# A change to a kernel

A Trainium2 kernel in raw Bass. Each change is traced through the code before it is run; then its result is given, and at the end why.

## The inputs

From the reference program:

~~~python
D_MODEL = 2048
BATCH = 1
SEQ = 256
DEPTH = 1
MIX_WIDTH = D_MODEL
RWKV_WIDTH = MIX_WIDTH // 2
RWKV_HEAD = 64
RWKV_HEADS = RWKV_WIDTH // RWKV_HEAD
DECAY_LORA = 64
AAA_LORA = 64
GATE_LORA = 160
RWKV_LN_EPS = 64e-5
ATT_WIDTH = MIX_WIDTH - RWKV_WIDTH
ATT_HEAD = 128
ATT_HEADS = ATT_WIDTH // ATT_HEAD
ATT_KV_HEADS = 2
IDX_HEADS = 16
IDX_HEAD = 64
TOPK_MAX = 256
Q_BLOCK = 128
ROPE_THETA = 500000.0
N_MEM = 256
CROSS_HEADS = 4
CROSS_HEAD = 128
D_FF = 4 * D_MODEL
NORM_EPS = 1e-5
RWKV_SPLITS = (RWKV_WIDTH, RWKV_WIDTH, RWKV_WIDTH, DECAY_LORA, AAA_LORA, GATE_LORA)
ATT_SPLITS = (ATT_WIDTH, ATT_KV_HEADS * ATT_HEAD, ATT_KV_HEADS * ATT_HEAD,
              IDX_HEADS * IDX_HEAD, IDX_HEAD, IDX_HEADS)
RWKV_COLS = sum(RWKV_SPLITS)
ATT_COLS = sum(ATT_SPLITS)
IN_COLS = RWKV_COLS + ATT_COLS
GRID_W = 64
CTX_LEN = 256
N_MIXERS = 3
N_MOD = 6
EPS = 1e-6
NEG_INF = -1e30
D_FF_2 = 5632
FFN_CONV = 3
CHUNK = 128
A_WIDTH = 2 * D_MODEL
A_GROUPS = 16
NA_HEADS = 16
def setup_inputs(seed=0):
    out = dict(first_inputs(seed))
    for name, value in second_inputs(seed + 1).items():
        if name != "x":
            out[name + "_2"] = value
    return out
def setup_inputs(seed=0):
    import zlib
    import numpy as np
    out = dict(_drawn_inputs(seed))
    spreads = {}
    factors = {'a0': 3.11,
     'k_k': 3.615,
     'lnx_w': 5.928,
     'lnx_b': 6.297,
     'norm_cross': 8.0,
     'norm_mem': 8.0,
     'norm_mlp': 7.546,
     'ffn_conv_b_2': 5.219}
    for name, (base, spread) in spreads.items():
        noise = np.random.default_rng([zlib.crc32(name.encode()), seed]).standard_normal(out[name].shape)
        drawn = base * np.exp(spread * noise) if base else spread * noise
        out[name] = jnp.asarray(drawn.astype(out[name].dtype))
    for name, factor in factors.items():
        out[name] = (out[name] * factor).astype(out[name].dtype)
    return out
~~~

## The kernel

This version passes the check below. Parts that the changes do not touch are left out, as marked.

~~~python
from contextlib import ExitStack
import numpy as np
import concourse.bass as bass
from concourse import mybir
F32 = mybir.dt.float32
F32R = mybir.dt.float32r
I32 = mybir.dt.int32
U8 = mybir.dt.uint8
ALU = mybir.AluOpType
ACT = mybir.ActivationFunctionType
AX_X = mybir.AxisListType.X
P = 128
# ... lines 13 to 64 left out
def make_mixers(nc, at, sem, A, K, e):
    proj, par, col, one, ps, ident, act_in = (e[x] for x in "proj par col one ps ident act_in".split())
# ... lines 67 to 86 left out
    def temps(name, shape, early, early_stride, late, late_stride):
        first, rest = lane(name + "_", shape, early, early_stride), lane(name, shape, late, late_stride)
# ... lines 89 to 113 left out
    blk = at("blk", [P, 2, P], O3 + 4 * K + 512)
# ... lines 115 to 174 left out
    def loads(act):
        act.dma_start(blk[:, :, :], A["const"][:, C_BLK1:C_BLK1 + 2, :]).then_inc(mk_in, 16)
# ... lines 177 to 832 left out
                masked(i + 1, 1)
            inverse(i)
            if more:
                first(i + 1)
            normed(i)
        low_part(3)
        for k in range(8):
            if k < 4:
                maxima(k + 4)
            if 1 <= k < 5:
                reciprocal(k + 3)
            if k == 6:
                split_first(0, 0)
            HA.wait(dve, 0, 0, f"h{k}")
            hd_(f"lo{k}", dve.tensor_tensor(act_in[:, 8 + k, T:2 * T], ps[:, 4 * (k % 2), 0:T],
                                            act_in[:, 8 + k, 0:T].bitcast(F32), ALU.subtract))
    lora_in = lambda q: proj[:, T_LORA + q, 1:TW]
    rows = lambda c: slice(CH * c, CH * c + CH)
    def norm_k_t(pe, i):
        for g in lanes:
            PA.wait(pe, g, i, "kq")
            if i:
                CA.wait(pe, g, i - 1, "zw")
            for b in range(2):
                ins = pe.matmul(sums_of(i, g)[:, 2 * b:2 * b + 2], kq[i][g][:, b * P:(b + 1) * P], blk[:, 0, 0:P:CH],
                         start=True, stop=True)
            PT.done(ins, g, "kn")
    def lora_t(pe, i):
        for g in lanes:
            if i > 1:
                YD.wait(pe, g, i - 2, "yn")
        for g in lanes:
            n, o = 2 * i + g, slice(g * T, (g + 1) * T)
            for k in range(2):
                r = rows(k)
                ins = pe.matmul(bank(i, k, "wa")[:, o], lwa(n, k)[r, :], lora_in(0)[r, :], start=True, stop=True)
            PT.done(ins, g, "wa")
    def gate_t(pe, i):
        for g in lanes:
            n = 2 * i + g
            if i:
                PD.wait(pe, g, i, "km")
            pe.matmul(bank(i, g, "g")[:, T:2 * T], lwa(n, 2), lora_in(1), start=True, stop=False)
            PT.done(pe.matmul(bank(i, g, "g")[:, T:2 * T], lwa(n, 3), lora_in(2), start=False, stop=True), g, "g")
    def spread(pe, out, x):
        for b in range(2):
            for hd in range(2):
                ins = pe.matmul(out[rows(hd), b * P:(b + 1) * P], x[:, 2 * b + hd:2 * b + hd + 1].to_broadcast([P, CH]), ident[:, :],
                         start=True, stop=True)
        return ins
    def spread_k_t(pe, i):
        for g in lanes:
            PD.wait(pe, g, i, "kv")
            if i:
                PA.wait(pe, g, i, "gg")
            PT.done(spread(pe, bank(i, g, "rb")[:, 0:T], rk[2 * (i % 2) + g][:, 4:8]), g, "rb")
    def bonus_t(pe, i):
        for g in lanes:
            PD.wait(pe, g, i, "bp")
            for z in lanes:
                PA.wait(pe, z, i, "aa")
            PT.done(pe.matmul(bank(i, g, "bs")[:, 0:T], blk[:, 0, :], bp[i][g][:, :], start=True, stop=True), g, "bs")
    def turn_t(pe, i, which=lanes):
        for g in which:
            q = 2 * (i % 2) + g
            if i:
                CA.wait(pe, g, i - 1, "y1")
                CD.wait(pe, g, i - 1, "n2")
            PD.wait(pe, g, i, "rt")
            for w, x in enumerate((ar[q], bk[q])):
                for b in range(2):
                    pe.transpose(bank(i, g, "tr")[:, (2 * w + b) * P:(2 * w + b + 1) * P], x[:, 0, b * P:(b + 1) * P],
                                 ident[:, :])
            for b in range(2):
                pe.transpose(bank(i, g, "tv")[:, b * P:(b + 1) * P], bk[q][:, 1, b * P:(b + 1) * P], ident[:, :])
                ins = pe.transpose(bank(i, g, "tv")[:, T + b * P:T + (b + 1) * P],
                                   tiles(2 * i + g)[2][:, b * P:(b + 1) * P], ident[:, :])
            PT.done(ins, g, "tr")
    def tensor(pe):
        mm = pe.matmul
# ... lines 913 to 918 stand in the diff
                PA.wait(pe, g, i, "tc")
# ... lines 920 to 925 stand in the diff
                    c = 2 * b + cc
                    o = (2 * w + b) * P
                    ins = mm(ps[rows(cc), 4 * g + 2 + hd, o:o + P], bk[q][rows(hd), w, CH * c:CH * c + CH],
                             av[rows(hd), c ^ 1:5 + c:4 + c - (c ^ 1), :], start=True, stop=True)
                CT.done(ins, g, "ll")
        def first(i):
            for g in lanes:
                q = 2 * (i % 2) + g
                if i:
                    YD.wait(pe, g, i - 1, "ve")
                av = ar[q].rearrange("p a (c t) -> p (a c) t", t=CH)
                for turned, b, hd, cc in quads:
                    c = 2 * b + cc
                    o = P * turned + CH // 2 * b
                    n_, t_ = av[rows(hd), c ^ 1, :], bk[q][rows(hd), 0, CH * c:CH * c + CH]
                    ins = mm(ps[rows(cc ^ turned), 4 * g + hd, o:o + CH // 2], t_ if turned else n_,
                             n_[:, 1:CH:2] if turned else t_[:, 0:CH:2], start=True, stop=True)
# ... lines 943 to 948 stand in the diff
                        ins = mm(ps[rows(1 - cc), 4 * g + 2, u * CH:(u + 1) * CH], lm[g][rows(cc), hd, 2 + b, 0:CH],
                                 tm[i][g][rows(cc), 2, b, CH * hd:CH * hd + CH], start=True, stop=True)
                CT.done(ins, g, "w")
        def product(i, lv):
            for g in lanes:
                CD.wait(pe, g, i, "t0" if lv == 1 else f"x{lv - 1}")
                for u, (hd, b) in enumerate(four):
                    for cc in range(2):
                        ins = mm(ps[rows(1 - cc), 4 * g, u * HC:(u + 1) * HC], lm[g][rows(cc), hd, b, 0:CH],
                                 half_of(xx[g][rows(cc), 0, u, :], lv, 0), start=True, stop=True)
                CT.done(ins, g, f"p{lv}")
        def doubled(i, lv):
            for g in lanes:
                CA.wait(pe, g, i, f"c{lv}")
                if lv > 1:
                    CD.wait(pe, g, i, f"z{lv - 1}")
                for u in range(4):
                    for cc in range(2):
                        k, f = rows(cc), rows(1 - cc)
                        if lv < 5:
                            mm(ps[k, 4 * g, T + u * HC:T + (u + 1) * HC], xx[g][f, 1, u, :], half_of(pp[g][f, u, :], lv, 0),
                               start=True, stop=True)
                        ins = mm(ps[f, 4 * g + 1, u * HC:(u + 1) * HC], pp[g][f, u, :], half_of(xx[g][f, 1, u, :], lv, 1),
                                 start=True, stop=True)
                CT.done(ins, g, f"q{lv}")
        def applied(i):
            for g in lanes:
                CD.wait(pe, g, i, "x5")
                CA.wait(pe, g, i, "zw")
                for u, (hd, b) in enumerate(four):
                    for cc in range(2):
                        f = rows(1 - cc)
                        ins = mm(ps[rows(cc), 4 * g, u * P:(u + 1) * P], xx[g][f, 1, u, :], aw[i][g][f, hd, b, :], start=True, stop=True)
                CT.done(ins, g, "au")
            for g in lanes:
                CA.wait(pe, g, i, "ac")
                if i < 3:
                    PD.wait(pe, g, i + 1, "bo")
                else:
                    HD.wait(pe, 0, 0, f"sm{2 + g}")
                for b in range(2):
                    o, y = slice(b * CH, b * CH + CH), slice(P + b * CH, P + b * CH + CH)
                    for step in range(3):
                        for hd in range(2):
                            for cc in range(2):
                                k, f, n = rows(cc), rows(hd), 4 * g + 1 + cc
                                if step == 0:
                                    mm(ps[f, n, o], pa[g][k, hd, b, 0:CH], lm[g][k, hd, b, CH:P], start=True, stop=True)
                                elif step == 1:
                                    mm(ps[f, n, y], pa[g][k, hd, b, CH:P], lm[g][k, hd, b, CH:P], start=True, stop=False)
                                else:
                                    ins = mm(ps[f, n, y], tm[i][g][k, 2, b, CH * hd:CH * hd + CH], lm[g][k, hd, 2 + b, CH:P],
                                             start=False, stop=True)
                CT.done(ins, g, "ry")
            for g in lanes:
                for step, c, hd in [(0, 1, 0), (0, 2, 0), (0, 1, 1), (0, 2, 1)] + [
                        (step, c, hd) for cs_ in ((0, 1), (2,)) for step in (1, 2) for hd in range(2) for c in cs_]:
                    o, b, f = rows(c % 2), c // 2, rows(hd)
                    bank, n_at = 4 * g + (0 if c == 1 else 3), (1, 1, 2)[c] * CH
                    if step == 0:
                        mm(ps[f, bank, 0:CH], pa[g][o, hd, b, 0:CH], tm[i][g][o, 0, b, f], start=True, stop=True)
                    elif step == 1:
                        mm(ps[f, bank, n_at:n_at + CH], tm[i][g][o, 0, b, f], pa[g][o, hd, b, CH:P], start=True, stop=False)
                    else:
                        ins = mm(ps[f, bank, n_at:n_at + CH], tm[i][g][o, 1, b, f], tm[i][g][o, 2, b, f], start=False, stop=True)
                CT.done(ins, g, "mn")
            for c in (1, 2):
                if c == 2 and i < 3:
                    turn_t(pe, i + 1, (0,))
                for g in lanes:
                    CD.wait(pe, g, i, "n2" if c == 1 else "s2")
                    if c == 1:
                        CA.wait(pe, g, i, "y1")
                    for hd in range(2):
                        f = rows(hd)
                        s = nn[g][f, 0, :] if c == 1 else st[g][f, 0, :]
                        ins = mm(ps[f, 4 * g + 1, CH * (c - 1):CH * c], mt[g][f, c - 1, :], s, start=True, stop=True)
                    CT.done(ins, g, f"s{c}")
            for g in lanes:
                CD.wait(pe, g, i, "s3")
                for hd in range(2):
                    f = rows(hd)
                    for c in range(1, 4):
                        s = nn[g][f, 0, :] if c == 1 else st[g][f, c - 2, :]
                        ins = mm(ps[f, 4 * g, CH * c:CH * c + CH], s, r2[g][f, CH * c:CH * c + CH], start=True, stop=True)
                CT.done(ins, g, "yy")
        def mean(i):
            for g in lanes:
                YD.wait(pe, g, i, "yd")
                YT.done(mm(ps[:, 4 * g, 0:T], blk[:, 1, :], y1[g][:, :], start=True, stop=True), g, "mu")
        def variance(i):
            for g in lanes:
                YA.wait(pe, g, i, "yq")
                for b in range(2):
                    ins = mm(ps[:, 4 * g, T + 2 * b:T + 2 * b + 2], yq[g][:, b * P:(b + 1) * P], blk[:, 1, 0:P:CH],
# ... lines 1044 to 1049 left out
        def scores(k):
            if k < 2:
                CA.wait(pe, k, 3, "zw")
            elif k < 4:
# ... lines 1054 to 1057 left out
            for b in range(2):
                ins = mm(ps[:, (2, 6, 3, 7)[k % 4], b * P:b * P + P * (b + 1)], proj[:, T_Q + k, 1 + b * P:1 + (b + 1) * P],
# ... lines 1060 to 1135 left out
def schedule(loop, iters, lens, split, evac, primed=0, ahead=None, aside=None, tail_first=False, early=None, first=None, firsts=3):
    S, R = sum(lens), RING + 1
# ... lines 1138 to 1145 left out
    def body(i, last):
        for p in range(R, S + R):
# ... lines 1148 to 1150 left out
            elif not last:
                split(i + 1, p - S)
            elif ahead and p - S < RING and not tail_first:
# ... lines 1154 to 1192 left out
        self.n0, self.g0, self.lens, self.iters, self.S = n0, g0, lens, iters, sum(lens)
# ... lines 1194 to 1203 left out
def build(nc, A, out):
# ... lines 1205 to 1276 left out
    ps = ctx.enter_context(nc.psum_tensor("ps", [P, 8, 512], F32))
# ... lines 1278 to 1508 left out
    def _(sp):
# ... lines 1510 to 1560 left out
    def _(pool):
# ... lines 1562 to 1600 left out
    def _(act):
# ... lines 1602 to 1884 left out
    def _(dve):
# ... lines 1886 to 1955 left out
        def prepare(nm, src, gain, shift=None, chunks=range(DC), ahead=None, at_once=False):
# ... lines 1957 to 1962 left out
            for j in chunks:
# ... lines 1964 to 1972 left out
                elif j and (nm != "mix" or j > 2):
# ... lines 1974 to 1982 left out
        def turned_prepare(nm, gain, shift, ahead):
# ... lines 1984 to 1986 left out
            for j in range(DC):
# ... lines 1988 to 1996 left out
                elif j > 1:
# ... lines 1998 to 2185 left out
        def final_norm(i, p):
            if p % 2:
                sum_ada(ADA_MLP + 8 * i + (p - 5) // 2)
            elif i == 1:
# ... lines 2190 to 2261 left out
    def _(pe):
        pe.sem_inc(slot_used, RING)
        def group(lin, i, g, x, ready, aside=None, tiles=4):
# ... lines 2265 to 2277 left out
            for s in range(n - 1):
# ... lines 2279 to 2288 left out
                if lin is not L["w_in"]:
# ... lines 2290 to 2292 left out
                    elif s == n - 2:
# ... lines 2294 to 2371 left out
        def run(nm, x, ready, aside=None):
            lin = L[nm]
            def body(i, _):
# ... lines 2375 to 2379 left out
        def stat(nm, after=None, parts=("ss", 12, 13, 14, 15)):
# ... lines 2381 to 2409 left out
        def warm(n, bank=stat_bank["mix"] + 2):
            for _ in range(n):
# ... lines 2412 to 2453 left out
        def attention(_, s):
# ... lines 2455 to 2641 left out
~~~

## The check

Each version is built for the chip and then run in the instruction-level simulator with its race detector on. The run must end, and the outputs must be finite and agree with the reference within bounds. A version can fail by a data race, a semaphore race, a deadlock, NaN or inf, wrong values, a read of memory that it has not written, or a refusal by the build. The simulator fills memory that was never written with NaN and refuses most reads of bytes that still belong to an earlier tile.

## Change 1, to the kernel above

~~~diff
--- before.py
+++ after.py
@@ -913,6 +913,9 @@
         HC = CH // 2
         four = [(hd, b) for hd in range(2) for b in range(2)]
         quads = [(w, b, hd, cc) for w in range(2) for b in range(2) for hd in range(2) for cc in range(2)]
+        def unused(n):
+            for _ in range(n):
+                mm(ps[:, 0, 384:512], blk[:, 0, :], blk[:, 0, :], start=True, stop=True)
         def chunk_products(i):
             for g in lanes:
                 q = 2 * (i % 2) + g
@@ -920,6 +923,7 @@
                 if i == 0:
                     PA.wait(pe, 1, i, "tc")
                 if i == 0 and g:
+                    unused(5)
                     pe.wait_ge(e["evac_done"], e["p_done"])
                 av = ar[q].rearrange("p a (c t) -> p (a c) t", t=CH)
                 for w, b, hd, cc in quads:
@@ -943,6 +947,8 @@
                 CT.done(ins, g, "ln")
         def applied_v(i):
             for g in lanes:
+                if i == 0:
+                    unused(5 + g)
                 CD.wait(pe, g, i, "l1")
                 for u, (hd, b) in enumerate(four):
                     for cc in range(2):
~~~

### Trace

1. Hunk by hunk.
   - Hunk 1 adds `unused(n)`: n matmuls with `blk[:, 0, :]` as both operands, into `ps[:, 0, 384:512]`. That is bank 0, all 128 partitions, bytes 1536 to 2047, with `start=True, stop=True`.
   - Hunk 2 calls `unused(5)` in `chunk_products` for i = 0, g = 1, before `pe.wait_ge(e["evac_done"], e["p_done"])`.
   - Hunk 3 calls `unused(5 + g)` in `applied_v` for i = 0, before `CD.wait(pe, g, i, "l1")`: 5 for lane 0 and 6 for lane 1.
   - No semaphore increment or wait is added or removed.

2. Operand legality. `blk` is [P, 2, P], so `blk[:, 0, :]` is K = 128 by 128 columns. `bonus_t` uses it as stationary, and `norm_k_t` uses `blk[:, 0, 0:P:CH]` as moving. Both roles therefore already occur with this dtype. The output is 128 fp32 columns inside one 2 KiB bank. This closes for the build.

3. Is `blk` loaded in time? The writer is `act.dma_start(blk[:, :, :], ...)`, which increments `mk_in` by 16. The printed code omits the wait on `mk_in`. `norm_k_t` and `bonus_t` read `blk[:, 0, :]` on the PE for batch 0. `bp` and the transposed `ar`, `bk` precede `chunk_products(0)`, so the new reads look later on that queue. The calling order itself is left out.

4. Does `start=True` destroy an open accumulation? The Trainium skill's PSUM page says that it clears the written bits of the whole bank on the quadrants written, leaving the data. One open-group candidate is `gate_t`, with `start=True, stop=False` and then `start=False, stop=True`, issued back to back. `first` writes bank 4g + hd with complete groups only. No printed group spans an `unused` call, and MATMULs on TensorE complete in program order. Closed.

5. Byte overlap with the mixing phase, bank 0.
   - `first(0)`, g = 0: o = 128·turned + 32·b, so its columns are 0:64 and 128:192.
   - `product`: u·32, columns 0:128.
   - `doubled`: T + u·32 with T = 256 (bank halves of 256 columns), columns 256:384.
   - The added write at 384:512 touches none of these. `applied` later writes `u*P:(u+1)*P`, up to 512, but with `start=True` on the same engine, so it replaces the leftovers before "au" is signalled.
   - `mn` and `yy` stay below 256. The stray product is never read as data.

6. Could an earlier tenant of columns 384:512 still be being read? Candidates are `"tr"`, which is 512 columns wide, `"tv"`, and `"g"` at T:2T. Before the first call the code has passed `PA.wait(pe, g, i, "tc")` for lane 0, plus `PA.wait(pe, 1, i, "tc")` at i = 0, and lane 1 waits again. If `tc` marks the transposed copies, as its use before rewriting banks 2 and 3 suggests, those tenants are free. The gate at batch 0 is read under `"gg"`, and `bank(0, g, "g")` is in omitted lines. Whether it lies in bank 0 cannot be formed. This remains a risk.

7. Does moving work ahead of `evac_done` matter? Lane 0 has already written banks 2 and 3 without that wait; lane 1 writes banks 6 and 7 after it. That is consistent with the wait guarding upper banks. It does not prove bank 0 free, but the batch-0 transposes being awaited for both lanes ahead of lane 0 suggests they sit in the low half. The bank map is omitted.

8. Same bank, different columns. After `first(0)` signals `ln`, a reader of bank 0 columns 0:192 can run while `unused(5)` or `unused(6)` writes 384:512. On silicon the PSUM page calls that a collision. Is the kernel's checked protocol by bytes? `product(lv + 1)` waits only on `x{lv}` and writes bank 4g columns 0:128, while `z{lv}` is awaited only by the following `doubled`, which reuses 256:384. If z reads those columns, the unchanged protocol leaves the same exposure. That points to byte ordering but is an inference, so step 7's risk and this one both stay open.

9. Progress: an added matmul waits on nothing and withholds no increment. `CT.done(ins, ...)` still receives the real `ins`, because `unused` returns nothing. No deadlock or semaphore change follows.

10. Weighing: no wrong-value path, no unwritten read and no hang appears. The riskiest access is the bank 0 write in `applied_v` ahead of `l1`; column disjointness, 384:512 against `doubled`'s last column 383, closes it by bytes. The leading failure, if one comes, is a data race with a bank 0 reader. The forecast is a pass.

Verdict before the run: it passes the check (chance of passing: 69 in 100).

### Result

The version failed with a data race.

~~~text
PsumBankConflict: PSUM bank conflict (core 0): PE WRITE(ps) and the earlier DVE READ(ps) both use PSUM bank 0, partitions 0-31, and nothing orders them: the earlier instruction is DVE instruction #357 and engine PE is only synchronized with DVE instructions through #345.
Prior Instruction I-7272 : DVE CopyPredicated out=[dt.float32@xx0_171_set+257:[[512, 128], [2, 128]]] in=[dt.int32@mk_191_set+193:[[1152, 128], [0, 2], [0, 2], [2, 32]], dt.float32@ps_set+128:[[4096, 128], [512, 2], [1, 64]]]  update:S[core_d0]++1
Current Instruction I-14359 :  PE Matmult out=[dt.float32@ps_set+384:[[4096, 128], [1, 128]]] in=[dt.float32@blk_192_set:[[256, 128], [1, 128]], dt.float32@blk_192_set:[[256, 128], [1, 128]]] start_tensor_calc=True stop_tensor_calc=True tile_size=(128, 128) tile_position=(0, 0) 
~~~

## Why change 1 failed

Another version passed the same check. Against the failing version:

~~~diff
--- before.py
+++ after.py
@@ -913,9 +913,9 @@
         HC = CH // 2
         four = [(hd, b) for hd in range(2) for b in range(2)]
         quads = [(w, b, hd, cc) for w in range(2) for b in range(2) for hd in range(2) for cc in range(2)]
-        def unused(n):
+        def unused(bank, n):
             for _ in range(n):
-                mm(ps[:, 0, 384:512], blk[:, 0, :], blk[:, 0, :], start=True, stop=True)
+                mm(ps[:, bank, 384:512], blk[:, 0, :], blk[:, 0, :], start=True, stop=True)
         def chunk_products(i):
             for g in lanes:
                 q = 2 * (i % 2) + g
@@ -923,7 +923,7 @@
                 if i == 0:
                     PA.wait(pe, 1, i, "tc")
                 if i == 0 and g:
-                    unused(5)
+                    unused(0, 5)
                     pe.wait_ge(e["evac_done"], e["p_done"])
                 av = ar[q].rearrange("p a (c t) -> p (a c) t", t=CH)
                 for w, b, hd, cc in quads:
@@ -937,6 +937,8 @@
                 q = 2 * (i % 2) + g
                 if i:
                     YD.wait(pe, g, i - 1, "ve")
+                elif g:
+                    unused(5, 9)
                 av = ar[q].rearrange("p a (c t) -> p (a c) t", t=CH)
                 for turned, b, hd, cc in quads:
                     c = 2 * b + cc
@@ -947,8 +949,8 @@
                 CT.done(ins, g, "ln")
         def applied_v(i):
             for g in lanes:
-                if i == 0:
-                    unused(5 + g)
+                if i == 0 and g:
+                    unused(3, 6)
                 CD.wait(pe, g, i, "l1")
                 for u, (hd, b) in enumerate(four):
                     for cc in range(2):
~~~

The message names DVE `CopyPredicated` reading `ps_set+128` with step 512, count 2 and 64 columns: banks 0 and 1, columns 128:192. Those are lane 0's outputs from `first(0)`: `o = P * turned + CH // 2 * b` and bank `4 * g + hd`, signalled by `CT.done(ins, g, "ln")`. The PE instruction writes `ps_set+384`, the `unused` target.

The message does not name the call. By elimination it is `unused(5 + g)` in `applied_v`, since the passing version keeps the `chunk_products` call in bank 0. Lane 0's call stands before `CD.wait(pe, g, i, "l1")`; PE was synchronized with DVE only through #345, and the read is #357. Lane 1's call follows lane 0's `l1` wait, but the printed code does not show whether that wait covers the read. Nothing orders write after read, and the deciding rule goes by bank and 32-partition quadrant, in both the message and the PSUM page. Columns 384:512 against 128:192 are no defence.

The repair drops lane 0's call. Lane 1's call, which already stood after lane 0's `l1` wait, moves to bank 3. That cures this pair, since `applied_v` no longer writes bank 0 through `unused`. Another hunk adds `unused(5, 9)` in `first` for lane 1 at i = 0; it writes bank 5 and has no part in the cure. The signature hunk only supplies the bank parameter.

A run on a chip would be harmed if the two overlapped: the PSUM page measured TensorE writes against VectorE reads at disjoint columns raising `PSUM_COLLISION`, with readers mostly getting wrong data. This kernel on a chip: not run.

The trace in hindsight. Step 8 went wrong. It described the right exposure, "a reader of bank 0 columns 0:192 can run while `unused(5)` or `unused(6)` writes 384:512", and cited the collision rule. It then leaned toward "byte ordering" from `x{lv}` and `z{lv}`, without seeing which columns the `z` work reads. Step 10 then used "column disjointness" to close what step 8 had left open. Step 5 had the columns right but treated them as the test.

The printed code was enough to suspect this, though it omits the DVE reader and the calling order: `first` fills bank `4 * g + hd` and signals `ln`, and the next printed PE wait on DVE for that lane is `l1`, below the added call. If DVE consumes `ln`, bank 0 has an unordered reader. The cited page does not excuse disjoint columns.

Step 7's doubt about bank 0 at the `chunk_products` call was not what failed: the passing version keeps that call as `unused(0, 5)`.

To carry over. When a matmul is added for its timing alone, check its output by PSUM bank and quadrant against every reader on another engine that earlier PE signals have released, and find the wait that precedes the write. Disjoint columns in that bank prove nothing.
